# A change to a kernel

A Trainium2 kernel in Tile. Each change is traced through the code before it is run; then its result is given, and at the end why.

## The inputs

From the reference program:

~~~python
D_MODEL = 1024
BATCH = 1
SEQ = 256
DEPTH = 2
N_HEADS = 8
N_KV_HEADS = 2
HEAD_DIM = 64
ATTN_WIDTH = N_HEADS * HEAD_DIM
KV_WIDTH = N_KV_HEADS * HEAD_DIM
WINDOW = 128
ROT_DIM = HEAD_DIM // 4
ROPE_THETA = 500000.0
HGRN_HEADS = 4
HGRN_HEAD_DIM = 128
HGRN_WIDTH = HGRN_HEADS * HGRN_HEAD_DIM
CHUNK = 64
NORM_EPS = 1e-6
MASK_VALUE = -1e30
SPLITS = (ATTN_WIDTH, KV_WIDTH, KV_WIDTH, ATTN_WIDTH,
          HGRN_WIDTH, HGRN_WIDTH, HGRN_WIDTH, HGRN_WIDTH,
          D_MODEL, D_MODEL)
IN_WIDTH = 2 * ATTN_WIDTH + 2 * KV_WIDTH + 4 * HGRN_WIDTH + 2 * D_MODEL
N_MIXERS = 2
N_A = (DEPTH + 1) // 2
N_B = DEPTH // 2
A_HEADS = 16
A_QK_DIM = 64
A_V_DIM = 64
A_KV_RANK = 256
IDX_HEADS = 8
IDX_DIM = 64
TOPK_MAX = 256
A_SPLITS = [A_HEADS * A_QK_DIM,
            A_HEADS * A_QK_DIM + A_KV_RANK,
            A_HEADS * A_QK_DIM + A_KV_RANK + IDX_HEADS * IDX_DIM,
            A_HEADS * A_QK_DIM + A_KV_RANK + IDX_HEADS * IDX_DIM + IDX_DIM]
B_HEADS = 8
def setup_inputs(seed=0):
    out = dict(first_inputs(seed))
    for name, value in second_inputs(seed + 1).items():
        if name != "x":
            out[name + "_2"] = value
    return out
def setup_inputs(seed=0):
    import zlib
    import numpy as np
    out = dict(_drawn_inputs(seed))
    spreads = {}
    factors = {'norm_w': 3.656,
     'attn_sinks': 8.0,
     'hgrn_norm_w': 5.477,
     'lb_logits': 8.0,
     'ada_b_2': 3.616,
     'a_kv_norm_2': 8.0,
     'b_subln_2': 8.0}
    for name, (base, spread) in spreads.items():
        noise = np.random.default_rng([zlib.crc32(name.encode()), seed]).standard_normal(out[name].shape)
        drawn = base * np.exp(spread * noise) if base else spread * noise
        out[name] = __import__('jax').numpy.asarray(drawn.astype(out[name].dtype))
    for name, factor in factors.items():
        out[name] = (out[name] * factor).astype(out[name].dtype)
    return out
~~~

## The kernel

This version passes the check below. Parts that the changes do not touch are left out, as marked.

~~~python
import bisect
import math
from contextlib import ExitStack
import numpy as np
import concourse.bass as bass
import concourse.tile as tile
from concourse import mybir
from concourse._compat import with_exitstack
F32 = mybir.dt.float32
F32R = mybir.dt.float32r
I32 = mybir.dt.int32
AF = mybir.ActivationFunctionType
ALU = mybir.AluOpType
AX = mybir.AxisListType
P = 128
T = 256
D = 1024
KD = D // P
DEPTH = 2
NEG = -1e30
HOLD = 130.0
GAP = 10000.0
HOLDERS = ("V", "S")
LEAD = 300
CYCLIC = ("raw", "hi", "lo")
SLOTS = {"raw": 3, "hi": 5, "lo": 5, "s4": 20, "tmp": 4, "s2": 9, "s1": 5, "s16": 48, "bankA": 4, "bankB": 4}
TAKEN = -3e38
DN_ALPHA = (2 * DEPTH) ** 0.25
LAM_INIT = 0.8 - 0.6 * math.exp(-0.3 * 1)
LEVELS = (1, 2, 4, 8, 16, 32, 64)
C_ID = 0
C_WIN = C_ID + P
C_TRI = C_WIN + P
C_TREE = C_TRI + P
C_RST = C_TREE + 64 * len(LEVELS)
C_FREQ = C_RST + 64
C_HOT = C_FREQ + 8
C_ONE = C_HOT + 384
C_END = C_ONE + 1
# ... lines 40 to 48 left out
        lo = 2 * m * (r // m)
# ... lines 50 to 61 left out
class XT:
    def __init__(self, hi, lo):
        self.parts = hi, lo
    def at(self, part, k, s):
        t = self.parts[part]
        per = t[0].shape[1]
        return t[k // per][:, k % per, s]
    def blk(self, part, k0, n, s):
        t = self.parts[part]
        per = t[0].shape[1]
        return t[k0 // per][:, k0 % per:k0 % per + n, s]
class Logical:
    def __init__(self, plan, cls, shape, dtype, name):
        self.plan, self.cls, self.shape, self.dtype, self.name = plan, cls, tuple(shape), dtype, name
        self.seen = []
        self.users = []
        self.slot = None
        self.real = None
        self.whole = cls.startswith("bank")
        n = 1
        for s in self.shape[1:]:
            n *= s
        idx = np.arange(n).reshape(self.shape[1:])
        self.view = View(self, (0, self.shape[0]), idx, ())
class View:
    def __init__(self, root, parts, idx, steps):
        self.root, self.parts, self.idx, self.steps = root, parts, idx, steps
    @property
    def shape(self):
        return (self.parts[1] - self.parts[0],) + self.idx.shape
    def __getitem__(self, key):
        if not isinstance(key, tuple):
            key = (key,)
        p, rest = key[0], key[1:]
        a, b, _ = p.indices(self.parts[1] - self.parts[0])
        parts = (self.parts[0] + a, self.parts[0] + b)
        return View(self.root, parts, self.idx[rest] if rest else self.idx, self.steps + (("get", key),))
    def bitcast(self, dt):
        return View(self.root, self.parts, self.idx, self.steps + (("bitcast", dt),))
    def to_broadcast(self, shape):
        return View(self.root, self.parts, np.broadcast_to(self.idx, tuple(shape[1:])),
                    self.steps + (("to_broadcast", shape),))
    def rearrange(self, pattern, **sizes):
        left, right = (side.replace("(", " ( ").replace(")", " ) ").split()[1:] for side in pattern.split("->"))
        groups, cur, names = [], None, []
        for tok in left:
            if tok == "(":
                cur = []
            elif tok == ")":
                groups.append(cur)
                cur = None
            elif cur is not None:
                cur.append(tok)
            else:
                groups.append([tok])
        dims = []
        for g, size in zip(groups, self.idx.shape, strict=True):
            known = 1
            for n in g:
                known *= sizes.get(n, 1)
            for n in g:
                dims.append(sizes.get(n, size // known))
                names.append(n)
        out = self.idx.reshape(dims)
        order, merged, cur = [], [], None
        for tok in right:
            if tok == "(":
                cur = []
            elif tok == ")":
                merged.append(cur)
                cur = None
            else:
                order.append(names.index(tok))
                if cur is not None:
                    cur.append(tok)
                else:
                    merged.append([tok])
        out = out.transpose(order)
        size = dict(zip(names, dims))
        shape = []
        for g in merged:
            n = 1
            for t in g:
                n *= size[t]
            shape.append(n)
        return View(self.root, self.parts, out.reshape(shape), self.steps + (("rearrange", (pattern, sizes)),))
    def resolve(self):
        ap = self.root.real
        for kind, arg in self.steps:
            if kind == "get":
                ap = ap[arg]
            elif kind == "rearrange":
                ap = ap.rearrange(arg[0], **arg[1])
            elif kind == "raw":
                ap = arg(ap)
            else:
                ap = getattr(ap, kind)(arg)
        return ap
    def mask(self):
        flat = np.unique(self.idx)
        a, b = int(flat[0]), int(flat[-1]) + 1
        return (a, b, None if b - a == flat.size else flat)
def overlap(x, y):
    (p, m), (q, n) = x, y
    if p[0] >= q[1] or q[0] >= p[1] or m[0] >= n[1] or n[0] >= m[1]:
        return False
    if m[2] is None and n[2] is None:
        return True
    if m[2] is None:
        return bool(((n[2] >= m[0]) & (n[2] < m[1])).any())
    if n[2] is None:
        return bool(((m[2] >= n[0]) & (m[2] < n[1])).any())
    return bool(np.intersect1d(m[2], n[2], assume_unique=True).size)
def covers(x, y):
    (p, m), (q, n) = x, y
    if p[0] > q[0] or p[1] < q[1] or m[0] > n[0] or m[1] < n[1]:
        return False
    if m[2] is None:
        return True
    if n[2] is None:
        return False
    return m[2].size >= n[2].size and bool(np.isin(n[2], m[2], assume_unique=True).all())
# ... lines 184 to 186 left out
WAIT = {("S", "S"): 153.0, ("S", "V"): 142.0, ("S", "PE"): 271.0, ("S", "SP"): 80.0,
# ... lines 188 to 190 left out
class Plan:
    WINDOW, COLUMNS = 3413.333, 3060.0
    def __init__(self, slots):
        self.ops = []
        self.tiles = []
        self.slots = slots
        self.anchor = True
        self.names = {}
    def tile(self, cls, shape, dtype, name):
        n = self.names[name] = self.names.get(name, -1) + 1
        t = Logical(self, cls, shape, dtype, f"{name}_{n}")
        self.tiles.append(t)
        return t.view
# ... lines 204 to 233 left out
    def after(self, o, q):
        if q is not None and q is not o and q not in o.preds:
            o.preds.add(q)
            q.succs.append(o)
# ... lines 238 to 244 left out
        after = {}
# ... lines 246 to 259 left out
    def schedule(self, engines, table_cost=1283.0, hwdge=450.0, dma_first=1150.0):
        WINDOW, COLUMNS = self.WINDOW, self.COLUMNS
# ... lines 262 to 393 left out
    def emit(self, make):
        for o in self.order:
            for t in o.tiles:
                if t.real is None:
                    t.real = make(t)
            res = lambda v: v.resolve() if isinstance(v, View) else v
            o.call(*[res(v) for v in o.args], **{k: res(v) for k, v in o.kw.items()})
class Recorder:
    def __init__(self, plan, eng, real, cost):
        self._p, self._e, self._r, self._c = plan, eng, real, cost
# ... lines 404 to 418 left out
TABLES = {AF.Exp: "exp", AF.Sigmoid: "sigmoid", AF.Ln: "ln", AF.Sin: "sin"}
def free_size(v):
    n = 1
    for s in v.shape[1:]:
        n *= s
    return n
# ... lines 425 to 444 left out
def cost_scalar(name, args, kw):
    n = free_size(args[0])
    c = (51 if args[1].root.whole else 94) + n / 1.2
    c += 93 * ("accum_out" in kw) + 93 * sum(isinstance(kw.get(k), View) for k in ("scale", "bias"))
    return c, TABLES.get(args[2]), ""
def cost_tensor(name, args, kw):
    if name == "transpose":
        return 107.0, 256.0, "pe"
    n = free_size(args[2])
    share = args[1].shape[0] / 128.0
    if args[1].root.dtype == F32R:
        return 2 + max(n, 256) / 2.4, n * share, "pe"
    return 4 + max(4 * n, 512) / 2.4, 4 * n * share, "pe"
def cost_dma(name, args, kw):
    v = args[0] if isinstance(args[0], View) else args[1]
    run = min(x.shape[-1] for x in args if hasattr(x, "shape"))
    return free_size(v) * 4 * v.shape[0] / 360.0 * (2 if run < 128 else 1), None, "dma"
def raw_view(v, fn):
    return View(v.root, v.parts, v.idx, v.steps + (("raw", fn),))
def rows(ap, off, n, parts=P):
    return bass.AP(tensor=ap.tensor, offset=ap.offset + off, ap=[[0, parts], [1, n]])
def record(nc, plan, a, out, dbg):
    slots = plan.slots
    V = Recorder(plan, "V", nc.vector, cost_vector)
    S = Recorder(plan, "S", nc.scalar, cost_scalar)
    PE = Recorder(plan, "PE", nc.tensor, cost_tensor)
    SP = Recorder(plan, "SP", nc.sync, cost_dma)
    def fixed(shape, dt, name):
        cls = "fixed_" + name
        slots[cls] = 1
        return plan.tile(cls, shape, dt, name)
    def dram(shape, name):
        cls = "dram"
        slots[cls] = slots.get(cls, 0) + 1
        return plan.tile(cls, shape, F32, name)
    def big(name, dt=F32):
        return plan.tile("s4", [P, 1024], dt, name)
    def tmpE(name):
        return plan.tile("tmp", [P, 1024], F32, name)
    tmpW = tmpE
    def half(name, dt=F32):
        return plan.tile("s2", [P, 512], dt, name)
    def small(name, n=16, dt=F32):
        return plan.tile("s16" if n <= 16 else "s1", [P, n], dt, name)
    def bankA(name):
        return plan.tile("bankA", [P, 512], F32, name)
    def bankB(name):
        return plan.tile("bankB", [P, 512], F32, name)
    def tt(o, x, y, op):
        return V.tensor_tensor(o, x, y, op=op)
    def stt(o, x, s, y, op0, op1, **kw):
        return V.scalar_tensor_tensor(o, x, s, y, op0=op0, op1=op1, **kw)
    def ts(o, x, s1, s2_, op0, op1=None):
        if op1 is None:
            return V.tensor_scalar(o, x, s1, None, op0=op0)
        return V.tensor_scalar(o, x, s1, s2_, op0=op0, op1=op1)
    def act(o, x, f, **kw):
        return S.activation(o, x, f, **kw)
    def later_load(dst, src):
        q = plan.ops[max(0, len(plan.ops) - 1 - LEAD)]
        plan.after(SP.dma_start(dst, src), q)
    def mm(o, l, r, first, last=False):
        return PE.matmul(o, l, r, start=first, stop=last, skip_group_check=True)
    def dump(name, ap):
        if name in dbg:
            SP.dma_start(dbg[name], ap)
    MUL, ADD, SUB, MAX, MIN = ALU.mult, ALU.add, ALU.subtract, ALU.max, ALU.min
# ... lines 512 to 517 left out
    def wunit(src, k, n, name):
        raw = plan.tile("raw", [P, 2048], F32, "raw")
        rv = raw[:, :k * n].rearrange("p (k n) -> p k n", k=k)
        SP.dma_start(rv, src)
        return split(rv, k, n, name)
    def split(rv, k, n, name):
        per = 1024 // n
        outs = []
        for k0 in range(0, k, per):
            kk = min(per, k - k0)
            hi = plan.tile("hi", [P, 1024], F32R, "whi")
            lo = plan.tile("lo", [P, 1024], F32R, "wlo")
# ... lines 530 to 535 left out
    def wcols(w, nk, c0, n, name):
        wv = w.rearrange("(k p) n -> p k n", p=P)
        per = max(1, 2048 // n)
        res = []
        for k0 in range(0, nk, per):
            kk = min(per, nk - k0)
            res += wunit(wv[:, k0:k0 + kk, c0:c0 + n], kk, n, name)
            background(1)
        return res
    def mm3_tok(o, xT, k, tb, w, first, last):
        s = slice(tb * P, tb * P + P)
        mm(o, xT.at(0, k, s), w[0], first)
        mm(o, xT.at(0, k, s), w[1], False)
        mm(o, xT.at(1, k, s), w[0], False, last)
    def mm3_feat(o, wh, wl, xT, k, s, first, last):
        mm(o, wh, xT.at(0, k, s), first)
        mm(o, wh, xT.at(1, k, s), False)
        mm(o, wl, xT.at(0, k, s), False, last)
    def gemm_tok(xT, ws, n, evac):
        nk = len(ws)
        for tb in range(2):
            o = bankA("gt")
            for k in range(nk):
                mm3_tok(o[:, :n], xT, k, tb, ws[k], k == 0, k == nk - 1)
            evac(tb, o[:, :n])
    def gemm_feat(xT, ws, n, evac):
        nk = len(ws)
        for c in range(0, n // P, 2):
            o = bankA("gf").rearrange("p (c t) -> p c t", c=2)
            for cc in range(2):
                cs = slice((c + cc) * P, (c + cc + 1) * P)
                for k in range(nk):
                    mm3_feat(o[:, cc], ws[k][0][:, cs], ws[k][1][:, cs], xT, k, slice(0, T),
                             cc == 0 and k == 0, False)
            evac(c // 2, o)
    def gemm_out(w, xT, evac):
        acc = [[bankA("go") for _ in range(2)] for _ in range(2)]
        for kh in range(2):
            ws = [wunit(w.rearrange("(k p) n -> p k n", p=P)[:, 4 * kh:4 * kh + 4, 512 * ch:512 * ch + 512], 4, 512,
                        "wo") for ch in range(2)]
            background(2)
            for i in range(4):
                tb, ch = (i % 2, i // 2) if kh == 0 else (i // 2, i % 2)
                for k in range(4):
                    mm3_tok(acc[tb][ch], xT, 4 * kh + k, tb, ws[ch][k], kh == 0 and k == 0, kh == 1 and k == 3)
        for tb in range(2):
            evac(tb, acc[tb])
    def new_xT(name, nk=8):
        return XT(*([big(f"{name}{w}{i}", F32R).rearrange("p (k t) -> p k t", k=4) for i in range(nk // 4)]
                    for w in "hl"))
    def new_xT4(name):
        return new_xT(name, 4)
    def to_xT(src, xT, k0, tb, n=4, dst=None):
        o = bankB("tr").rearrange("p (k t) -> p k t", k=4)
        for j in range(n):
            PE.transpose(o[:, j], src[:, j * P:(j + 1) * P], ident)
        s = slice(tb * P, tb * P + P)
        put_xT(o[:, :n], xT, k0, n, s)
    def to_xT_affine(src, xT, k0, tb, A, B=None):
        o = bankB("tr").rearrange("p (k t) -> p k t", k=4)
        for j in range(4):
            PE.transpose(o[:, j], src[:, j * P:(j + 1) * P], ident)
        s = slice(tb * P, tb * P + P)
        hi, lo = (xT.blk(w, k0, 4, s) for w in (0, 1))
        if B is None:
            for j in range(4):
                act(hi[:, j], o[:, j], AF.Copy, scale=A[:, k0 + j:k0 + j + 1])
                stt(lo[:, j], o[:, j], A[:, k0 + j:k0 + j + 1], hi[:, j].bitcast(F32), MUL, SUB)
            return
        f = half("aff").rearrange("p (k t) -> p k t", k=4)
        for j in range(4):
            ts(f[:, j], o[:, j], A[:, k0 + j:k0 + j + 1], B[:, k0 + j:k0 + j + 1], MUL, ADD)
        act(hi, f, AF.Copy)
        tt(lo, f, hi.bitcast(F32), SUB)
    def put_xT(src, xT, k0, n, s):
        hi = xT.blk(0, k0, n, s)
        act(hi, src, AF.Copy)
        tt(xT.blk(1, k0, n, s), src, hi.bitcast(F32), SUB)
    def rsqrt(dst, ssq, n, scale, eps):
        v = small("rv", 8)[:, :n]
        y = small("ry", 8)[:, :n]
        t = small("rt", 8)[:, :n]
        b = small("rb", 8, I32)[:, :n]
        s26 = 2.0 ** 26
        ts(v, ssq, scale * s26, eps * s26, MUL, ADD)
        ts(b, v.bitcast(I32), 1, None, ALU.logical_shift_right)
        ts(y.bitcast(I32), b, -1.0, float(0xDF3759DF - 2 ** 32), MUL, ADD)
        for i, c in enumerate((3.0, 12.0, 768.0)):
            if n == 1:
                stt(t, y, v, y, MUL, MUL)
            else:
                tt(t, y, y, MUL)
                tt(t, t, v, MUL)
            stt(dst if i == 2 else y, t, c, y, SUB, MUL)
    pending = []
    def background(n):
        for _ in range(n):
            if pending:
                go = pending.pop(0)
                if go is not None:
                    go()
    def flush():
        while pending:
            background(1)
    xsrc = a["x"].rearrange("o (b p) d -> p (o b) d", p=P)
    SP.dma_start(x[:, 0], xsrc[:, 0])
    SP.dma_start(cst, a["consts"])
    SP.dma_start(x[:, 1], xsrc[:, 1])
    vec1, vec2 = half("vec1")[:, :P], half("vec2")[:, :P]
    VG, VB, VF, VC, VL, VN = 0, 32, 64, 72, 80, 88
    V.memset(vec1, 0.0)
    V.memset(vec2, 0.0)
    for r0, name, n in ((VG, "ln_g_2", 32), (VB, "ln_b_2", 32), (VF, "final_norm_w", 8), (VC, "c_2", 8),
                        (VL, "lb_logits", 8), (VN, "norm_w", 16)):
        s = a[name]
        SP.dma_start(vec1[r0:r0 + n], bass.AP(tensor=s.tensor, offset=s.offset, ap=[[P, n], [1, P]]))
    s = a["ada_b_2"]
    SP.dma_start(vec2[:96], bass.AP(tensor=s.tensor, offset=s.offset, ap=[[P, 96], [1, P]]))
    pos_i = fixed([P, 2], I32, "pos_i")
    SP.dma_start(pos_i, a["positions"].rearrange("o (b p) -> p (o b)", p=P))
    sinkr = fixed([P, 2, 8], F32, "sinkr")
    SP.dma_start(sinkr, rows(a["attn_sinks"], 0, 16).rearrange("p (l h) -> p l h", l=2))
# ... lines 658 to 682 left out
    CC = fixed([P, 2, 16], F32, "CC")
    SS = fixed([P, 2, 16], F32, "SS")
# ... lines 685 to 690 left out
    MAGIC = 1.5 * 2.0 ** 23
    for sh in (17, 6, 0):
# ... lines 693 to 703 left out
    act(hs, ang, AF.Sin, scale=0.5)
# ... lines 705 to 713 left out
    SH_T, SC_T, G_T, SH_C, SC_C, G_C = range(6)
    def ada_split(l, sp):
        accs = {}
        def unit(u):
            def go():
                raw = plan.tile("raw", [P, 2048], F32, "raw")
                rv = raw.rearrange("p (k n) -> p k n", k=2)
                wv = a["ada_w_2"][l].rearrange("(k p) n -> p k n", p=P)
                SP.dma_start(rv, wv[:, 2 * u:2 * u + 2, sp * D:(sp + 1) * D])
                if u == 0:
                    accs["a"] = big("acc")
                acc = accs["a"]
                for k in range(2):
                    kk = 2 * u + k
                    if kk == 0:
                        ts(acc, rv[:, k], sc_col[:, 0:1], None, MUL)
                    else:
                        stt(acc, rv[:, k], sc_col[:, kk:kk + 1], acc, MUL, ADD)
                if u == 3:
                    o = bankB("ad")
                    plan.anchor = False
                    for j in range(8):
                        PE.matmul(o[:, j:j + 1], acc[:, j * P:(j + 1) * P], one, start=j == 0, stop=True,
                                  skip_group_check=True)
                    plan.anchor = True
                    tt(modc[l][:, sp], o[:, :8], col2[:, l * 48 + sp * 8:l * 48 + sp * 8 + 8], ADD)
            return go
        return [unit(u) for u in range(4)]
    grow_d = [[dram([8, P], f"grow{l}{i}") for i in range(2)] for l in range(DEPTH)]
    affA = [fixed([P, 2, 8], F32, f"affA{l}") for l in range(DEPTH)]
    affB = [fixed([P, 2, 8], F32, f"affB{l}") for l in range(DEPTH)]
    def derive_aff(l, i):
        c = modc[l]
        sc, sh = (SC_T, SH_T) if i == 0 else (SC_C, SH_C)
        def go():
            if i == 0 and l == 0:
                stt(affA[l][:, i], c[:, sc], 1.0, col1[:, VF:VF + 8], ADD, MUL)
                V.tensor_copy(affB[l][:, i], c[:, sh])
                return
            n = 16 * l + 8 * i - 8 if i == 0 else 16 * l
            stt(affA[l][:, i], c[:, sc], 1.0, col1[:, VG + n:VG + n + 8], ADD, MUL)
            stt(affB[l][:, i], c[:, sc], 1.0, col1[:, VB + n:VB + n + 8], ADD, MUL)
            tt(affB[l][:, i], affB[l][:, i], c[:, sh], ADD)
        return go
    def derive_g(l, i):
        def go():
            d = small("gp1", 8)
            ts(d, modc[l][:, G_T if i == 0 else G_C], 1.0, None, ADD)
            o = bankB("dr")
            plan.anchor = False
            PE.transpose(o[:8, :P], d, ident)
            plan.anchor = True
            r = small("drow", P)
            V.tensor_copy(r[:8], o[:8, :P])
            SP.dma_start(grow_d[l][i], r[:8])
        return go
    def g_row(l, i):
        t = big("grow")
        later_load(t, raw_view(grow_d[l][i], lambda ap: bass.AP(tensor=ap.tensor, offset=ap.offset, ap=[[0, P], [1, D]])))
        return t
    def in_row(ap, off, name, n=D):
        t = big(name)
        later_load(t[:, :n], rows(ap, off, n))
        return t
    def ada(l, sps, then, spacing):
        us = [u for sp in sps for u in ada_split(l, sp)]
        for u in us:
            pending.extend([None] * spacing + [u])
        pending.extend(then)
    pending.extend([None] * 8)
    ada(0, (SC_T, SH_T), [derive_aff(0, 0)], 2)
    ada(0, (G_T,), [derive_g(0, 0)], 2)
    ada(0, (SC_C, SH_C), [derive_aff(0, 1)], 2)
    def softmax_group(banks, biases, nh, nk, den, nm, name, sink=None, pre=None):
        mx = small("mx")
        ps = []
        for j in range(2):
            s = half("sc" + name)
            sv = s[:, :nh * nk].rearrange("p (h k) -> p h k", h=nh)
            bv = banks[j][:, :nh * nk].rearrange("p (h k) -> p h k", h=nh)
            for i in range(nh):
                c = 2 * i + j
                V.tensor_tensor_reduce(sv[:, i], bv[:, i], biases(j, i), 1.0, -3.0e38, ADD, MAX, mx[:, c:c + 1])
            ps.append(sv)
        n = 2 * nh
        if sink is None:
            ts(nm[:, :n], mx[:, :n], -1.0, None, MUL)
        else:
            stt(nm[:, :n], mx[:, :n], -1.0, sink, MUL, MIN)
        for j in range(2):
            for i in range(nh):
                c = 2 * i + j
                act(ps[j][:, i], ps[j][:, i], AF.Exp, bias=nm[:, c:c + 1], accum_out=den[:, c:c + 1])
        return ps
# ... lines 808 to 823 left out
    def normed(tb):
        ssq = small("ssq", 8)
        h = tmpE("h")
        act(h, x[:, tb], AF.Square, accum_out=ssq[:, :1])
        rs = small("rs", 8)
        rsqrt(rs[:, :1], ssq[:, :1], 1, 1.0 / D, 1e-6)
        ts(h, x[:, tb], rs[:, :1], None, MUL)
        return h, rs
    def silu_tok(ws, xT, name):
        t = big(name)
        def evac(tb, o):
            d = t[:, tb * 512:(tb + 1) * 512]
            act(d, o, AF.Sigmoid)
            tt(d, d, o, MUL)
        gemm_tok(xT, ws, 512, evac)
        return t
    def first_layer(l):
# ... lines 841 to 843 left out
        xT = new_xT("hT")
        for tb in range(2):
            h, _ = normed(tb)
            for q in range(2):
                to_xT_affine(h[:, q * 512:(q + 1) * 512], xT, 4 * q, tb, col1[:, VN + 8 * l:VN + 8 * l + 8])
        vh = big("vh")
        def evac_v(tb, o):
            act(vh[:, tb * 512:(tb + 1) * 512], o, AF.Copy)
        gemm_tok(xT, wcols(w, KD, 2304, 512, "i"), 512, evac_v)
        kin, lf, qin = big("kin"), tmpW("lf"), big("qin")
        v4 = lambda t: t.rearrange("p (h t) -> p h t", h=4)
        def evac_f(c, o):
            d = slice(2 * c, 2 * c + 2)
            act(v4(lf)[:, d], o, AF.Sigmoid)
            act(v4(kin)[:, d], o, AF.Sigmoid, scale=-1.0)
            for h in range(2 * c, 2 * c + 2):
                ts(v4(lf)[:, h], v4(lf)[:, h], oml[:, l, h:h + 1], lb[:, l, h:h + 1], MUL, ADD)
                ts(v4(kin)[:, h], v4(kin)[:, h], oml[:, l, h:h + 1], None, MUL)
        gemm_feat(xT, wcols(w, KD, 1792, 512, "f"), 512, evac_f)
        def evac_q(c, o):
            d = slice(2 * c, 2 * c + 2)
            act(v4(qin)[:, d], o, AF.Sigmoid)
            tt(v4(qin)[:, d], v4(qin)[:, d], o, MUL)
        gemm_feat(xT, wcols(w, KD, 1280, 512, "q"), 512, evac_q)
        tiny = tmpE("tiny")
        BIG = 2.0 ** 80
# ... lines 870 to 881 left out
        AT = big("AT")
# ... lines 883 to 890 left out
        def pairs(t, m_):
            return t.rearrange("p (n two m) -> p n two m", two=2, m=m_)
        for li, m_ in enumerate(LEVELS):
            E = tmpE("E")
            W = tmpW("W")
# ... lines 896 to 917 left out
        E = tmpE("E")
        W = tmpW("W")
# ... lines 920 to 934 left out
        AX_ = half("AX")
# ... lines 936 to 941 left out
        for tb in range(2):
# ... lines 943 to 963 left out
        for tb in range(2):
            qkv.append(big("qkv"))
        wq = wcols(w, KD, 0, 512, "aq")
        def evac_aq(tb, o):
            act(qkv[tb][:, :512], o, AF.Copy, scale=0.125)
        gemm_tok(xT, wq, 512, evac_aq)
        def evac_kv(tb, o):
            act(qkv[tb][:, 512:768], o, AF.Copy)
# ... lines 972 to 975 left out
        for tb in range(2):
# ... lines 977 to 997 left out
        for tb in range(2):
# ... lines 999 to 1003 left out
            for p0, p1 in groups:
# ... lines 1005 to 1014 left out
                es = small("es", 8)
                tt(es[:, :2 * nh], nm[:, :2 * nh], nsink[:, hs_], SUB)
                act(es[:, :2 * nh], es[:, :2 * nh], AF.Exp)
                tt(es[:, :2 * nh], es[:, :2 * nh], den[:, :2 * nh], ADD)
                V.reciprocal(rden[:, hs_], es[:, :2 * nh])
                pT = transpose_probs(ps, nh, nk, "a")
                for c in range(2 * nh):
                    h = 2 * p0 + c
                    for kb in range(nk // P):
                        mm(o_ps[:, h * 64:(h + 1) * 64], pT[c, kb],
                           qkv[kb][:, 640 + 64 * (h // 4):704 + 64 * (h // 4)], firsto, kb == nk // P - 1)
                        firsto = False
            ao = half("ao")
            tt(ao.rearrange("p (h d) -> p h d", d=64), o_ps.rearrange("p (h d) -> p h d", d=64),
               rden[:, :, None].to_broadcast([P, 8, 64]), MUL)
            tt(ao, ao, zz[:, tb * 512:(tb + 1) * 512], MUL)
            dump(f"a{l}{tb}", ao)
            to_xT(ao, aT, 0, tb)
        mT = new_xT("mT")
        for ch in range(2):
            gates = []
            for gi, c0 in ((0, 3328), (1, 4352)):
                gt = big(f"gate{gi}").rearrange("p (c t) -> p c t", c=4)
                def evac_g(c, o):
                    act(gt[:, 2 * c:2 * c + 2], o, AF.Copy)
                gemm_feat(xT, wcols(w, KD, c0 + 512 * ch, 512, "gate"), 512, evac_g)
                act(gt, gt, AF.Sigmoid)
# ... lines 1042 to 1044 left out
            for c in range(2):
                banks = []
                for ws, xs in ((wa, aT), (wb, bT)):
                    o = bankA("up").rearrange("p (c t) -> p c t", c=2)
                    for cc in range(2):
                        cs = slice((2 * c + cc) * P, (2 * c + cc + 1) * P)
                        for k in range(4):
                            mm3_feat(o[:, cc], ws[k][0][:, cs], ws[k][1][:, cs], xs, k, slice(0, T),
# ... lines 1053 to 1060 left out
        def evac_o(tb, banks):
            for ch in range(2):
                xs = x[:, tb, 512 * ch:512 * ch + 512]
                tt(xs, xs, banks[ch], ADD)
        gemm_out(a["w_out"][l], mT, evac_o)
        dump(f"x{l}", x)
    def relative_bias():
        o = bankB("rb")
        q = plan.ops[-1]
        plan.after(PE.matmul(o[:16, :384], relx[:33], cst[:33, C_HOT:C_HOT + 384], start=True, stop=True), q)
        grow = half("grow")[:16, :384]
        V.tensor_copy(grow, o[:16, :384])
        skew = dram([16, P, 384], "skew")
        SP.dma_start(skew, grow[:, None, :].to_broadcast([16, P, 384]))
        return skew
    for l in range(DEPTH):
        first_layer(l)
        if l == 0:
            skew = relative_bias()
        if dbg.get("stop") == f"first{l}":
            return
    flush()
    tbias = [big(f"tbias{g}").rearrange("p (h k) -> p h k", h=4) for g in range(4)]
    for g in range(4):
        off = 4 * g * P * 384 + P - 1
        later_load(tbias[g], raw_view(skew, lambda ap, off=off: bass.AP(
            tensor=ap.tensor, offset=ap.offset + off, ap=[[383, P], [P * 384, 4], [1, 256]])))
    fw = in_row(a["final_norm_w"], 0, "fw")
    xT = new_xT("hT")
    for tb in range(2):
        h, rs = normed(tb)
        for q in range(2):
            to_xT_affine(h[:, q * 512:(q + 1) * 512], xT, 4 * q, tb, affA[0][:, 0], affB[0][:, 0])
        tt(x[:, tb], h, fw, MUL)
    dump("xf", x)
    def layer_norm(tb, banks, g1, gr, br, xT, A, B):
        t, h = tmpW("lnt"), tmpE("lnh")
        for q in range(2):
            s = slice(512 * q, 512 * q + 512)
            tt(t[:, s], banks[q], g1[:, s], MUL)
        sm = small("lsm", 8)
        stt(t, x[:, tb], DN_ALPHA, t, MUL, ADD, accum_out=sm[:, :1])
        ts(sm[:, 1:2], sm[:, :1], -1.0 / D, None, MUL)
        act(h, t, AF.Square, bias=sm[:, 1:2], accum_out=sm[:, 2:3])
        rs = small("rs", 8)
        rsqrt(rs[:, :1], sm[:, 2:3], 1, 1.0 / D, 1e-5)
        ts(t, t, sm[:, 1:2], rs[:, :1], ADD, MUL)
        if xT is not None:
            for q in range(2):
                to_xT_affine(t[:, q * 512:(q + 1) * 512], xT, 4 * q, tb, A, B)
        tt(t, t, gr, MUL)
        tt(x[:, tb], t, br, ADD)
    def out_proj(w, mT, l, xT):
        g1 = g_row(l, 0)
        gr, br = in_row(a["ln_g_2"], (2 * l) * D, "lng"), in_row(a["ln_b_2"], (2 * l) * D, "lnb")
        gemm_out(w, mT, lambda tb, banks: layer_norm(tb, banks, g1, gr, br, xT, affA[l][:, 1], affB[l][:, 1]))
    def mlp(l, xT, xT_next):
        last = l == DEPTH - 1
        acc = [[bankA("dn") for _ in range(2)] for _ in range(2)]
        w2v = a["mlp_w2_2"][l].rearrange("(k p) n -> p k n", p=P)
        for f in range(8):
            w1 = wcols(a["mlp_w1_2"][l], KD, 512 * f, 512, "w1")
            uT = new_xT4("uT")
            if f < 2:
                for tb in range(2):
                    o = bankB("uo")
                    for k in range(KD):
                        mm3_tok(o, xT, k, tb, w1[k], k == 0, k == KD - 1)
                    r = half("ur")
                    act(r, o, AF.Relu)
                    act(r, r, AF.Square)
                    to_xT(r, uT, 0, tb)
            else:
                for c in range(2):
                    o = bankB("uo").rearrange("p (c t) -> p c t", c=2)
                    for cc in range(2):
                        cs = slice((2 * c + cc) * P, (2 * c + cc + 1) * P)
                        for k in range(KD):
                            mm3_feat(o[:, cc], w1[k][0][:, cs], w1[k][1][:, cs], xT, k, slice(0, T),
                                     cc == 0 and k == 0, False)
                    r = half("ur").rearrange("p (c t) -> p c t", c=2)
                    act(r, o, AF.Relu)
                    act(r, r, AF.Square)
                    hi, lo = (uT.blk(w_, 2 * c, 2, slice(0, T)) for w_ in (0, 1))
                    V.tensor_copy(hi, r)
                    tt(lo, r, hi.bitcast(F32), SUB)
            w2 = []
            for k in range(0, 4, 2):
                w2 += wunit(w2v[:, 4 * f + k:4 * f + k + 2], 2, 1024, "w2")
                background(1)
            for tb in range(2):
                for ch in range(2):
                    for k in range(4):
                        cs = slice(512 * ch, 512 * ch + 512)
                        mm3_tok(acc[tb][ch], uT, k, tb, (w2[k][0][:, cs], w2[k][1][:, cs]),
                                f == 0 and k == 0, f == 7 and k == 3)
        g1 = g_row(l, 1)
        gr, br = in_row(a["ln_g_2"], (2 * l + 1) * D, "lng"), in_row(a["ln_b_2"], (2 * l + 1) * D, "lnb")
        A, B = (None, None) if last else (affA[l + 1][:, 0], affB[l + 1][:, 0])
        for tb in range(2):
            layer_norm(tb, acc[tb], g1, gr, br, xT_next, A, B)
    def dsa(xT, mT):
        w = a["a_w_in_2"][0]
        wv = w.rearrange("(k p) n -> p k n", p=P)
        kvn = in_row(a["a_kv_norm_2"], 0, "kvn", 256)
        cT = XT(*([half("cT" + w_, F32R).rearrange("p (k t) -> p k t", k=2)] for w_ in "hl"))
        ikT = half("ikT")[:, :T]
        iw = [small("iw", 8) for _ in range(2)]
        iscale = 8 ** -0.5 * 64 ** -0.5
        def evac_c(tb, o):
            ssq, rs = small("ssq", 8), small("rs", 8)
            ck = half("ck")
            ik = small("ik", P)
            act(ck[:, 256:], o[:, :256], AF.Square, accum_out=ssq[:, :1])
            act(ik.rearrange("p (e d) -> p e d", e=2), o[:, None, 256:320].to_broadcast([P, 2, 64]), AF.Copy)
            rsqrt(rs[:, :1], ssq[:, :1], 1, 1.0 / 256, 1e-5)
            stt(ck[:, :256], o[:, :256], rs[:, :1], kvn[:, :256], MUL, MUL)
            ts(iw[tb], o[:, 320:328], iscale, None, MUL)
            o2 = bankB("tc")
# ... lines 1180 to 1183 left out
        for k0 in (0, 4):
            raw = plan.tile("raw", [P, 2048], F32, "raw")
# ... lines 1186 to 1192 left out
        def evac_iq(tb, o):
            iq = half("iq")
            act(iq, o, AF.Copy)
            o2 = bankB("ti")
            for i in range(4):
                PE.transpose(o2[:, i * P:(i + 1) * P], iq[:, i * P:(i + 1) * P], ident)
            act(iqT[:, :, tb * P:(tb + 1) * P], o2.rearrange("p (i t) -> p i t", i=4), AF.Copy)
        gemm_tok(xT, wcols(w, KD, 1280, 512, "iq"), 512, evac_iq)
        selb = []
        for tb in range(2):
# ... lines 1203 to 1240 left out
        raw = plan.tile("raw", [P, 2048], F32, "raw")
        ukr = raw.rearrange("p (i r) -> p i r", i=8)
        SP.dma_start(ukr, uk)
        for q in range(2):
            wt = []
            for rc in range(2):
# ... lines 1247 to 1249 left out
                hi = plan.tile("hi", [P, 1024], F32R, "whi")[:, :512]
                lo = plan.tile("lo", [P, 1024], F32R, "wlo")[:, :512]
# ... lines 1252 to 1254 left out
            def evac_k(c, o):
                act(kT[q][:, 2 * c:2 * c + 2], o, AF.Copy)
# ... lines 1257 to 1259 left out
        raw = plan.tile("raw", [P, 2048], F32, "raw")
# ... lines 1261 to 1266 left out
            def evac_vv(tb, o):
                act(vt[tb][:, cs], o, AF.Copy)
# ... lines 1269 to 1271 left out
        for hg in range(2):
            def evac_q(c, o):
                act(qT[hg][:, 2 * c:2 * c + 2], o, AF.Copy, scale=0.125)
            gemm_feat(xT, wcols(w, KD, 512 * hg, 512, "dq"), 512, evac_q)
            for tb in range(2):
# ... lines 1277 to 1281 left out
                for p0 in range(0, 4, nh):
# ... lines 1283 to 1296 left out
                    den, nm = small("den"), small("nm")
                    ps = softmax_group(banks, lambda j, i: bs[j][:, i], nh, nk, den, nm, "d")
                    V.reciprocal(rden[:, 2 * p0:2 * p0 + 2 * nh], den[:, :2 * nh])
                    pT = transpose_probs(ps, nh, nk, "d")
                    for c in range(2 * nh):
                        h = 2 * p0 + c
                        hv = 8 * hg + h
                        for kb in range(nk // P):
                            mm(o_ps[:, h * 64:(h + 1) * 64], pT[c, kb], vt[kb][:, hv * 64:(hv + 1) * 64],
                               firsto, kb == nk // P - 1)
                            firsto = False
                ao = half("ao")
                tt(ao.rearrange("p (h d) -> p h d", d=64), o_ps.rearrange("p (h d) -> p h d", d=64),
                   rden[:, :, None].to_broadcast([P, 8, 64]), MUL)
                dump(f"dsa{tb}{hg}", ao)
                to_xT(ao, mT, 4 * hg, tb)
    def diff(xT, mT):
        w = a["b_w_in_2"][0]
        lr = small("lr", 256)
        later_load(lr, rows(a["b_lambda_2"], 0, 256))
        pr = small("lp", 256)
        l4 = lr.rearrange("p (m two d) -> p m two d", two=2, d=64)
        prv = pr[:, :P].rearrange("p (m d) -> p m d", d=64)
        tt(prv, l4[:, :, 0], l4[:, :, 1], MUL)
# ... lines 1321 to 1323 left out
        lam = small("lam", 8)
        tt(lam[:, :1], ls[:, 2:3], ls[:, 3:4], SUB)
        ts(lam[:, :1], lam[:, :1], LAM_INIT, None, ADD)
        sub = small("sub", P)
# ... lines 1328 to 1336 left out
            def evac_vv(tb, o):
                act(vt[tb][:, cs], o, AF.Copy)
            gemm_tok(xT, wcols(w, KD, 2048 + 512 * ch, 512, "bv"), 512, evac_vv)
        for hg in range(2):
            def evac_q(c, o):
                act(qT[hg][:, 2 * c:2 * c + 2], o, AF.Copy, scale=0.125)
            def evac_k(c, o):
                act(kT[hg][:, 2 * c:2 * c + 2], o, AF.Copy)
            gemm_feat(xT, wcols(w, KD, 512 * hg, 512, "bq"), 512, evac_q)
            gemm_feat(xT, wcols(w, KD, 1024 + 512 * hg, 512, "bk"), 512, evac_k)
            for tb in range(2):
# ... lines 1348 to 1351 left out
                for p0 in range(0, 4, nh):
# ... lines 1353 to 1372 left out
                    for n_, (i, kb) in enumerate(todo):
                        h = p0 + i
                        hv = 4 * hg + h
                        mm(o_ps[:, h * P:(h + 1) * P], pt[:, n_ * P:(n_ + 1) * P], vt[kb][:, hv * P:(hv + 1) * P],
                           firsto, kb == nk // P - 1)
                        firsto = False
                sq = half("sq")
                act(sq, o_ps, AF.Square)
                r4, rr = small("r4", 8), small("rr", 8)
                V.tensor_reduce(r4[:, :4], sq.rearrange("p (h d) -> p h d", h=4), AX.X, ADD)
                rsqrt(rr[:, :4], r4[:, :4], 4, 1.0 / P, 1e-5)
                ao = half("ao")
                av = ao.rearrange("p (h d) -> p h d", h=4)
                tt(av, o_ps.rearrange("p (h d) -> p h d", h=4), rr[:, :4, None].to_broadcast([P, 4, P]), MUL)
                tt(av, av, sub[:, None, :].to_broadcast([P, 4, P]), MUL)
                dump(f"diff{tb}{hg}", ao)
                to_xT(ao, mT, 4 * hg, tb)
    ada(0, (G_C,), [derive_g(0, 1)], 1)
    ada(1, (SC_T, SH_T), [derive_aff(1, 0)], 1)
    ada(1, (G_T,), [derive_g(1, 0)], 1)
    ada(1, (SC_C, SH_C), [derive_aff(1, 1)], 1)
    ada(1, (G_C,), [derive_g(1, 1)], 1)
    mT = new_xT("mT")
    dsa(xT, mT)
    if dbg.get("stop") == "dsa":
        return
    xT = new_xT("hT")
    out_proj(a["a_w_o_2"][0], mT, 0, xT)
# ... lines 1401 to 1404 left out
    mT = new_xT("hT")
    diff(xT2, mT)
    xT = new_xT("mT")
    out_proj(a["b_w_o_2"][0], mT, 1, xT)
    dump("xa1", x)
    mlp(1, xT, None)
    osrc = out.rearrange("o (b p) d -> p (o b) d", p=P)
    for tb in range(2):
        SP.dma_start(osrc[:, tb], x[:, tb])
@with_exitstack
def kernel_body(ctx: ExitStack, tc: tile.TileContext, a, out, dbg=None):
    nc = tc.nc
    plan = Plan(dict(SLOTS))
    record(nc, plan, a, out, dbg or {})
    plan.time = plan.schedule(("PE", "V", "S", "SP"))
    if dbg is not None:
        dbg["plan"] = plan
    sb = ctx.enter_context(tc.tile_pool(name="sb", bufs=1))
    ps = ctx.enter_context(tc.tile_pool(name="ps", bufs=1, space=bass.MemoryType.PSUM))
    dp = ctx.enter_context(tc.tile_pool(name="dp", bufs=1, space=bass.MemoryType.DRAM))
    ctx.enter_context(tc.manual_schedule())
    def make(t):
        pool = ps if t.whole else dp if t.cls == "dram" else sb
        tag = t.name if t.cls == "dram" else f"{t.cls}_{t.slot}"
        return pool.tile(list(t.shape), t.dtype, name=t.name, tag=tag, bufs=1)
    plan.emit(make)
_INS = ["x", "positions", "norm_w", "w_in", "attn_sinks", "hgrn_norm_w", "w_up_attn", "w_up_hgrn", "w_out",
# ... lines 1432 to 1434 left out
def kernel(**inputs):
# ... lines 1436 to 1442 left out
    for name in _INS + ["consts"]:
        arr = host_consts() if name == "consts" else _np.ascontiguousarray(inputs[name])
        arrays[f"in_{name}_dram"] = arr
        aps[name] = nc.dram_tensor(f"in_{name}_dram", arr.shape, _mybir.dt.from_np(arr.dtype),
                                   kind="ExternalInput").ap()
    out = nc.dram_tensor("out_0_dram", (1, T, D), _mybir.dt.float32, kind="ExternalOutput").ap()
# ... lines 1449 to 1453 left out
~~~

## The check

Each version is built for the chip and then run in the instruction-level simulator with its race detector on. The run must end, and the outputs must be finite and agree with the reference within bounds. A version can fail by a data race, a semaphore race, a deadlock, NaN or inf, wrong values, a read of memory that it has not written, or a refusal by the build. The simulator fills memory that was never written with NaN and refuses most reads of bytes that still belong to an earlier tile. Tile gives a tile its slot at its first write; tiles of one tag take their slots in the order in which the code first writes them, while other ready work may be reordered; a deadlock over slots is found when the kernel is built.

## Change 1, to the kernel above

~~~diff
--- before.py
+++ after.py
@@ -22,6 +22,8 @@
 GAP = 10000.0
 HOLDERS = ("V", "S")
 LEAD = 300
+ADA0, ADA1, ADA2 = 0, 1, (3, 3, 3, 3, 3)
+QUIET = (True, False, True, True)
 CYCLIC = ("raw", "hi", "lo")
 SLOTS = {"raw": 3, "hi": 5, "lo": 5, "s4": 20, "tmp": 4, "s2": 9, "s1": 5, "s16": 48, "bankA": 4, "bankB": 4}
 TAKEN = -3e38
@@ -597,14 +599,19 @@
             PE.transpose(o[:, j], src[:, j * P:(j + 1) * P], ident)
         s = slice(tb * P, tb * P + P)
         hi, lo = (xT.blk(w, k0, 4, s) for w in (0, 1))
-        if B is None:
-            for j in range(4):
-                act(hi[:, j], o[:, j], AF.Copy, scale=A[:, k0 + j:k0 + j + 1])
-                stt(lo[:, j], o[:, j], A[:, k0 + j:k0 + j + 1], hi[:, j].bitcast(F32), MUL, SUB)
-            return
         f = half("aff").rearrange("p (k t) -> p k t", k=4)
         for j in range(4):
-            ts(f[:, j], o[:, j], A[:, k0 + j:k0 + j + 1], B[:, k0 + j:k0 + j + 1], MUL, ADD)
+            sc = A[:, k0 + j:k0 + j + 1]
+            sh = None if B is None else B[:, k0 + j:k0 + j + 1]
+            if k0 == 0:
+                if B is None:
+                    ts(f[:, j], o[:, j], sc, None, MUL)
+                else:
+                    ts(f[:, j], o[:, j], sc, sh, MUL, ADD)
+            elif B is None:
+                act(f[:, j], o[:, j], AF.Copy, scale=sc)
+            else:
+                act(f[:, j], o[:, j], AF.Identity, scale=sc, bias=sh)
         act(hi, f, AF.Copy)
         tt(lo, f, hi.bitcast(F32), SUB)
     def put_xT(src, xT, k0, n, s):
@@ -628,13 +635,15 @@
                 tt(t, t, v, MUL)
             stt(dst if i == 2 else y, t, c, y, SUB, MUL)
     pending = []
+    quiet = [False]
     def background(n):
         for _ in range(n):
-            if pending:
+            if pending and not quiet[0]:
                 go = pending.pop(0)
                 if go is not None:
                     go()
     def flush():
+        quiet[0] = False
         while pending:
             background(1)
     xsrc = a["x"].rearrange("o (b p) d -> p (o b) d", p=P)
@@ -780,10 +789,10 @@
         for u in us:
             pending.extend([None] * spacing + [u])
         pending.extend(then)
-    pending.extend([None] * 8)
-    ada(0, (SC_T, SH_T), [derive_aff(0, 0)], 2)
-    ada(0, (G_T,), [derive_g(0, 0)], 2)
-    ada(0, (SC_C, SH_C), [derive_aff(0, 1)], 2)
+    pending.extend([None] * ADA0)
+    ada(0, (SC_T, SH_T), [derive_aff(0, 0)], ADA1)
+    ada(0, (G_T,), [derive_g(0, 0)], ADA1)
+    ada(0, (SC_C, SH_C), [derive_aff(0, 1)], ADA1)
     def softmax_group(banks, biases, nh, nk, den, nm, name, sink=None, pre=None):
         mx = small("mx")
         ps = []
@@ -850,6 +859,7 @@
         def evac_v(tb, o):
             act(vh[:, tb * 512:(tb + 1) * 512], o, AF.Copy)
         gemm_tok(xT, wcols(w, KD, 2304, 512, "i"), 512, evac_v)
+        quiet[0] = True
         kin, lf, qin = big("kin"), tmpW("lf"), big("qin")
         v4 = lambda t: t.rearrange("p (h t) -> p h t", h=4)
         def evac_f(c, o):
@@ -1030,6 +1040,7 @@
             tt(ao, ao, zz[:, tb * 512:(tb + 1) * 512], MUL)
             dump(f"a{l}{tb}", ao)
             to_xT(ao, aT, 0, tb)
+        quiet[0] = False
         mT = new_xT("mT")
         for ch in range(2):
             gates = []
@@ -1095,26 +1106,45 @@
     dump("xf", x)
     def layer_norm(tb, banks, g1, gr, br, xT, A, B):
         t, h = tmpW("lnt"), tmpE("lnh")
-        for q in range(2):
-            s = slice(512 * q, 512 * q + 512)
+        sm = small("lsm")
+        col = lambda i: sm[:, i:i + 1]
+        halves = [slice(0, 512), slice(512, 1024)]
+        for q, s in enumerate(halves):
             tt(t[:, s], banks[q], g1[:, s], MUL)
-        sm = small("lsm", 8)
-        stt(t, x[:, tb], DN_ALPHA, t, MUL, ADD, accum_out=sm[:, :1])
-        ts(sm[:, 1:2], sm[:, :1], -1.0 / D, None, MUL)
-        act(h, t, AF.Square, bias=sm[:, 1:2], accum_out=sm[:, 2:3])
+            stt(t[:, s], x[:, tb, s], DN_ALPHA, t[:, s], MUL, ADD, accum_out=col(q))
+            if q == 0:
+                ts(col(2), col(0), -2.0 / D, None, MUL)
+            act(h[:, s], t[:, s], AF.Square, bias=col(2), accum_out=col(3 + q))
+        tt(col(5), col(0), col(1), ADD)
+        stt(col(7), col(5), -1.0 / D, col(2), MUL, SUB)
+        stt(col(8), col(7), -1.0, col(7), MUL, MUL)
+        ts(col(6), col(5), -1.0 / D, None, MUL)
+        tt(col(9), col(3), col(4), ADD)
+        stt(col(10), col(9), 1.0 / D, col(8), MUL, ADD)
         rs = small("rs", 8)
-        rsqrt(rs[:, :1], sm[:, 2:3], 1, 1.0 / D, 1e-5)
-        ts(t, t, sm[:, 1:2], rs[:, :1], ADD, MUL)
-        if xT is not None:
-            for q in range(2):
-                to_xT_affine(t[:, q * 512:(q + 1) * 512], xT, 4 * q, tb, A, B)
+        rsqrt(rs[:, :1], col(10), 1, 1.0, 1e-5)
+        if xT is None:
+            for s in halves:
+                stt(t[:, s], t[:, s], col(6), gr[:, s], ADD, MUL)
+                stt(x[:, tb, s], t[:, s], rs[:, :1], br[:, s], MUL, ADD)
+                SP.dma_start(out.rearrange("o (b p) d -> p (o b) d", p=P)[:, tb, s], x[:, tb, s])
+            return
+        for q, s in enumerate(halves):
+            if q == 0:
+                ts(t[:, s], t[:, s], col(6), rs[:, :1], ADD, MUL)
+            else:
+                tt(col(11), col(6), rs[:, :1], MUL)
+                act(t[:, s], t[:, s], AF.Identity, scale=rs[:, :1], bias=col(11))
+            to_xT_affine(t[:, s], xT, 4 * q, tb, A, B)
         tt(t, t, gr, MUL)
         tt(x[:, tb], t, br, ADD)
     def out_proj(w, mT, l, xT):
+        quiet[0] = QUIET[1 + 2 * l]
         g1 = g_row(l, 0)
         gr, br = in_row(a["ln_g_2"], (2 * l) * D, "lng"), in_row(a["ln_b_2"], (2 * l) * D, "lnb")
         gemm_out(w, mT, lambda tb, banks: layer_norm(tb, banks, g1, gr, br, xT, affA[l][:, 1], affB[l][:, 1]))
     def mlp(l, xT, xT_next):
+        quiet[0] = False
         last = l == DEPTH - 1
         acc = [[bankA("dn") for _ in range(2)] for _ in range(2)]
         w2v = a["mlp_w2_2"][l].rearrange("(k p) n -> p k n", p=P)
@@ -1160,6 +1190,7 @@
         for tb in range(2):
             layer_norm(tb, acc[tb], g1, gr, br, xT_next, A, B)
     def dsa(xT, mT):
+        quiet[0] = QUIET[0]
         w = a["a_w_in_2"][0]
         wv = w.rearrange("(k p) n -> p k n", p=P)
         kvn = in_row(a["a_kv_norm_2"], 0, "kvn", 256)
@@ -1311,6 +1342,7 @@
                 dump(f"dsa{tb}{hg}", ao)
                 to_xT(ao, mT, 4 * hg, tb)
     def diff(xT, mT):
+        quiet[0] = QUIET[2]
         w = a["b_w_in_2"][0]
         lr = small("lr", 256)
         later_load(lr, rows(a["b_lambda_2"], 0, 256))
@@ -1387,11 +1419,10 @@
                 tt(av, av, sub[:, None, :].to_broadcast([P, 4, P]), MUL)
                 dump(f"diff{tb}{hg}", ao)
                 to_xT(ao, mT, 4 * hg, tb)
-    ada(0, (G_C,), [derive_g(0, 1)], 1)
-    ada(1, (SC_T, SH_T), [derive_aff(1, 0)], 1)
-    ada(1, (G_T,), [derive_g(1, 0)], 1)
-    ada(1, (SC_C, SH_C), [derive_aff(1, 1)], 1)
-    ada(1, (G_C,), [derive_g(1, 1)], 1)
+    for l, sps, then, spacing in ((0, (G_C,), derive_g(0, 1), ADA2[0]), (1, (SC_T, SH_T), derive_aff(1, 0), ADA2[1]),
+                                  (1, (G_T,), derive_g(1, 0), ADA2[2]), (1, (SC_C, SH_C), derive_aff(1, 1), ADA2[3]),
+                                  (1, (G_C,), derive_g(1, 1), ADA2[4])):
+        ada(l, sps, [then], spacing)
     mT = new_xT("mT")
     dsa(xT, mT)
     if dbg.get("stop") == "dsa":
@@ -1408,9 +1439,6 @@
     out_proj(a["b_w_o_2"][0], mT, 1, xT)
     dump("xa1", x)
     mlp(1, xT, None)
-    osrc = out.rearrange("o (b p) d -> p (o b) d", p=P)
-    for tb in range(2):
-        SP.dma_start(osrc[:, tb], x[:, tb])
 @with_exitstack
 def kernel_body(ctx: ExitStack, tc: tile.TileContext, a, out, dbg=None):
     nc = tc.nc
~~~

### Trace

1. The hunks in order.
- Constants: `ADA0, ADA1, ADA2 = 0, 1, (3, 3, 3, 3, 3)` and `QUIET = (True, False, True, True)`.
- `to_xT_affine`: every case now goes through an `aff` tile (class s2). V fills it when `k0 == 0`, S otherwise.
- `background` and `flush`: a flag `quiet` stops the popping of `pending`.
- First `ada` calls: lead 0, spacing 1.
- `first_layer`: quiet is raised after the "i" GEMM and lowered before the gates.
- `layer_norm`: statistics by halves in `lsm` (16 columns), a tail for `xT is None` that stores to `out`, and a split normalisation.
- `out_proj`, `mlp`, `dsa`, `diff`: each sets `quiet[0]`.
- Second `ada` calls: same groups, spacing 3 instead of 1.
- The final store loop is removed.

2. `to_xT_affine` operands. `ts(f[:, j], o[:, j], sc, None, MUL)` has one PSUM tensor input and a [P,1] pointer, writing SBUF; the Trainium skill's PSUM page allows VectorE one PSUM tensor input. `act(f[:, j], o[:, j], AF.Identity, scale=sc, bias=sh)` reads PSUM on ScalarE with pointer scale and bias, also allowed. For j = 0..3 all four blocks of `f` are written before `act(hi, f, AF.Copy)` reads them, and `lo` is `f` minus the rounded `hi`. The values are the old ones, provided that `A` and `B` hold data; steps 5 to 7 look at that.

3. `layer_norm` arithmetic. With S0, S1 the half sums, col(2) = -2·S0/1024 = -S0/512, minus the first half's mean m0. Both Square calls use it as bias, so col(3)+col(4) is the sum of (t-m0)². col(5) = S0+S1, col(7) = -mean + m0, col(8) = -(m0-mean)², and col(10) = sum/1024 - (mean-m0)², which is the variance. `rsqrt` now takes scale 1.0, which fits.
 Column 2 is written at q = 0 before either Square. The highest column is 11, inside 16. The second half is t·rs + col(6)·rs, equal to (t-mean)·rs. This closes as correct.

4. The last tail: t = (t-mean)·gr, then x = t·rs + br, then the store of `x[:, tb, s]` by halves. For two tb and two halves the four stores cover [128, 2, 1024] of `out`, so the removed loop leaves no gap. `mlp(1, xT, None)` is the only printed call with None; both `out_proj` calls pass an xT. Nothing is lost here.

5. First batch of `pending` (layer 0: SC_T, SH_T, G_T, SC_C, SH_C), spacing 1: entries 16+1, 8+1, 16+1, total 43. Is anything left over by quiet? After both first layers the code calls `flush()`, which sets `quiet[0] = False` and drains the list. So `affA[0]`, `affB[0]` and the two layer-0 rows other than G_C are ready: `to_xT_affine(..., affA[0][:, 0], affB[0][:, 0])` is recorded after the flush. That closes for layer 0, and `pending` starts empty for the second batch.

6. Second batch. `pending.extend([None] * spacing + [u])` with spacing 3 gives 4 entries per unit and 4 units per split, then the `then` entry. Positions at which each derivation is popped:
- `derive_g(0, 1)`: 16+1 = 17.
- `derive_aff(1, 0)`: 17+32+1 = 50.
- `derive_g(1, 0)`: 50+16+1 = 67.
- `derive_aff(1, 1)`: 67+32+1 = 100.
- `derive_g(1, 1)`: 100+17 = 117.
 The old spacing of 1 gave 9, 26, 35, 52 and 61.

7. How many pops happen before each reader?
- `dsa` opens with `quiet[0] = QUIET[0]`, True. Its `wcols` calls reach `background(1)` but `if pending and not quiet[0]` fails, so 0 pops.
- `out_proj(..., 0, xT)`: `QUIET[1 + 0]` is False. `gemm_out` runs `background(2)` for kh = 0 and 1: 4 pops, total 4.
- `mlp(0, ...)` lowers quiet. For each f, `wcols` has per = 2048//512 = 4, so k0 = 0, 4: 2 pops. The w2 loop over k = 0, 2 gives 2 more. At f = 0 the total is 8, at f = 3 it is 20, at f = 7 it is 36.
 `g_row(0, 1)` is recorded after f = 7; `derive_g(0, 1)` went at pop 17, during f = 3. That row is safe.

8. Is `affA[1][:, 0]` written before its reader? In `mlp(0)`, `last` is False, so `A, B = (affA[l + 1][:, 0], affB[l + 1][:, 0])`, and `layer_norm` passes them to `to_xT_affine`, where `ts(f[:, j], o[:, j], sc, sh, MUL, ADD)` reads them. This is recorded after 36 pops, and `derive_aff(1, 0)` is the 50th. By pop 36, nineteen entries of the second group (8 units at 4 apiece) have gone, so 4 of its 8 units have been recorded; the SC_T column is complete at entry 33 and SH_T is not. No other printed line writes `affA[1]` or `affB[1]`; each is a `fixed` tile of its own class. The read precedes every write in record order, so the recorder can attach no producer, and the later writes come after it.

9. Could an omitted line drain the list? Lines 1401 to 1404 stand between `out_proj` and `mT = new_xT("hT")` and hold the `mlp(0, ...)` call; a `flush()` there ahead of it would save this read, and nothing printed shows one. The omitted lines of `split` cannot be checked for a `background` call either. `mlp` and `out_proj` are printed in full and neither flushes. The old spacing needed 26 pops where `out_proj(0)` and `mlp(0)` supply 36, so the old code needed no flush there.

10. Later readers. `diff` and `out_proj(1)` are quiet (`QUIET[2]`, `QUIET[3]` True), so the total stays 36. `g_row(1, 0)` then loads `grow_d[1][0]`, whose writer is entry 67, and `affA[1][:, 1]` waits for entry 100. `mlp(1)` adds 32, reaching 68, so `derive_g(1, 1)` at 117 is never recorded and `g_row(1, 1)` loads a DRAM tile that nothing writes. These are further faults of the same kind.

11. Weighing. The statistics, the affine path and the output tail hold. The starved queue is certain from the printed counts: 36 pops against 50 needed. The first reader met is `ts`/`act` with `affA[1][:, 0]` and `affB[1][:, 0]` in the layer norm of `mlp(0)`, on a tile with no earlier write. The forecast is a refused read of never-written memory; NaN would be the next form of the same fault.

Verdict before the run: it reads memory that it has not written, or goes out of bounds (chance of passing: 5 in 100).

### Result

The version read memory that it had not written, or went out of bounds.

~~~text
RuntimeError: Attempt to read data for sbuf tensor affA1_0_7592 (id: 1090) accessed memory that's uninitialized
~~~

## Trying a fix

Steps 7 and 8 found it: `affA1_0` is `affA[1]`, read after 36 pops while its writer is entry 50. Step 10 adds three starved readers. Under the kept `QUIET`, entry 28+4·spacing pressure is cured at `ADA2`: zeros put the derivations at 5, 14, 19, 28, 33.

~~~diff
--- before.py
+++ after.py
@@ -23,5 +23,5 @@
 HOLDERS = ("V", "S")
 LEAD = 300
-ADA0, ADA1, ADA2 = 0, 1, (3, 3, 3, 3, 3)
+ADA0, ADA1, ADA2 = 0, 1, (0, 0, 0, 0, 0)
 QUIET = (True, False, True, True)
 CYCLIC = ("raw", "hi", "lo")
~~~

The second batch shrinks to 33 entries, and `out_proj` and `mlp` of layer 0 pop 36, so every layer-1 column and row is recorded before its reader, with three pops to spare. The units now come close together, so the `raw` ring and the s4 slots are pressed harder inside `mlp(0)`; `acc` is held for fewer pops, which eases that. A fault hidden in later code remains possible, but the arithmetic of the new layer norm was recounted as sound. Chance of passing: 85 in 100.

The patched version passed the check.

The run confirms the cure: with `ADA2` at zeros every layer-1 derivation is recorded inside the 36 pops; that count rests on the left-out `mlp(0, ...)` call. The patched version was not run on a chip. "28+4·spacing" is false: `derive_aff(1, 1)` is entry 28 + 24·spacing. Given up is the wide spacing. By the printed counts, `flush()` before `g_row(l, 1)` in `mlp` would also record each producer before its reader, but it would keep the wide spacing only for the first 36 entries and record the other 81 in one go; it was not tried.

## Why change 1 failed

The deciding rule comes from the code: what sits in `pending` exists for the recorder only once its closure is popped, so a producer must be popped before its reader is recorded. No edge can be drawn to an operation not yet recorded. Before the change nothing silenced `background`, and spacing 1 placed each derivation ahead of its reader.

A chip would be harmed too: scale and shift are not computed by then, so the layer would use whatever bytes lie there.

The trace in hindsight. Steps 7 and 8 decided it and hold.

One false detail, in step 5: "the two layer-0 rows other than G_C". The first batch holds a single row, `derive_g(0, 0)`.

Step 9 left open whether a left-out line drains the list; the result settles that none did so before the read. Step 10's later faults were never reached by the failing run; in the patched version the whole second batch is 33 entries, which removes them as well.

To carry over. When a change spaces out or silences a queue of deferred recording work, count the pops available before each reader against its producer's place in the queue, above all where no flush or forced drain stands between them.
